# A change to a kernel

A Trainium2 kernel in raw Bass. Each change is traced through the code before it is run; then its result is given, and at the end why.

## The inputs

From the reference program:

~~~python
D_MODEL = 1024
BATCH = 1
SEQ = 256
DEPTH = 2
N_A_LAYERS = DEPTH // 2
N_B_LAYERS = DEPTH - N_A_LAYERS
MLSTM_HEADS = 4
MLSTM_INNER = 2 * D_MODEL
MLSTM_HEAD_DIM = MLSTM_INNER // MLSTM_HEADS
CONV_WIDTH = 4
MLSTM_CHUNK = 128
ATTN_HEADS = 16
ATTN_HEAD_DIM = D_MODEL // ATTN_HEADS
MOBA_BLOCK = 256
MOBA_TOPK = 3
MOBA_QCHUNK = 32
N_EXPERTS = 16
N_GROUPS = 4
EXPERTS_PER_GROUP = N_EXPERTS // N_GROUPS
MOE_TOPK = 2
D_FF_EXPERT = 512
MOE_ROW_BLOCK = 256
DEEPNORM_ALPHA = (2.0 * DEPTH) ** 0.25
DEEPNORM_BETA = (8.0 * DEPTH) ** -0.25
LN_EPS = 1e-5
N_MOD_PER_LAYER = 6
D_FF = 2816
FFN_RESID = 0.5
EPS = 1e-6
GM_WIDTH = 512
GM_GROUPS = 4
GM_GROUP_DIM = GM_WIDTH // GM_GROUPS
GM_CHUNK = 128
MLA_HEADS = 8
MLA_Q_RANK = 384
MLA_KV_RANK = 256
MLA_NOPE = 64
MLA_ROPE = 32
MLA_QK_DIM = MLA_NOPE + MLA_ROPE
MLA_V = 64
MLA_WIDTH = MLA_HEADS * MLA_V
ROPE_THETA = 10000.0
Q_BLOCK = 128
SSD_HEADS = 8
SSD_HEAD_DIM = 64
SSD_INNER = SSD_HEADS * SSD_HEAD_DIM
SSD_GROUPS = 2
def setup_inputs(seed=0):
    out = dict(first_inputs(seed))
    for name, value in second_inputs(seed + 1).items():
        if name != "x":
            out[name + "_2"] = value
    return out
def setup_inputs(seed=0):
    import zlib
    import numpy as np
    out = dict(_drawn_inputs(seed))
    spreads = {}
    factors = {'a_gn_g': 8.0,
     'a_skip': 8.0,
     'gm_v_norm_2': 7.39,
     'mla_q_norm_2': 8.0,
     'mla_kv_norm_2': 5.56,
     'mla_q_gain_2': 8.0,
     'mla_k_gain_2': 8.0,
     'ssd_conv_b_2': 3.019}
    for name, (base, spread) in spreads.items():
        noise = np.random.default_rng([zlib.crc32(name.encode()), seed]).standard_normal(out[name].shape)
        drawn = base * np.exp(spread * noise) if base else spread * noise
        out[name] = __import__('jax').numpy.asarray(drawn.astype(out[name].dtype))
    for name, factor in factors.items():
        out[name] = (out[name] * factor).astype(out[name].dtype)
    return out
~~~

## The kernel

This version passes the check below. Parts that the changes do not touch are left out, as marked.

~~~python
from contextlib import ExitStack
import numpy as np
import concourse.bass as bass
from concourse import mybir
F32 = mybir.dt.float32
F32R = mybir.dt.float32r
I32 = mybir.dt.int32
ALU = mybir.AluOpType
ACT = mybir.ActivationFunctionType
AX = mybir.AxisListType
P = 128
T = 256
TT = T // P
D = 1024
DC = D // P
DEPTH = 2
# ... lines 17 to 25 left out
CONV = 4
PAD = CONV - 1
# ... lines 28 to 34 left out
GMW = 512
GMG = 4
QR = 384
KVR = 256
MH = 8
NOPE = 64
ROPE = 32
HR = ROPE // 2
QK = NOPE + ROPE
MV = 64
SH = 8
SHD = 64
SI = SH * SHD
SG = 2
XBC = SI + 2 * SG * P
O_U, O_V, O_CQ, O_CKV, O_KR = 0, GMW, 2 * GMW, 2 * GMW + QR, 2 * GMW + QR + KVR
O_Z = O_KR + ROPE
O_XBC = O_Z + SI
# ... lines 53 to 84 left out
        self.sem, self.seen = sem, {}
    def upto(self, who, n=1):
        self.seen[who] = self.seen.get(who, 0) + n
        return self.seen[who]
def build(nc, A, out):
    ctx = ExitStack()
    with ctx:
# ... lines 92 to 97 left out
        H = sb("H", [P, DC, T])
# ... lines 99 to 102 left out
        SQ = sb("SQ", [P, DC, T])
        pcol = sb("pcol", [P, 4, P])
        ident = sb("ident", [P, P])
        ones = sb("ones", [P, P])
        upper = sb("upper", [P, TT, T])
        neg_st = sb("neg_st", [P, TT, T])
        neg_qk = sb("neg_qk", [P, TT, T])
# ... lines 110 to 113 left out
        gmw = sb("gmw", [P, DEPTH, GMG, P])
        bsb = sb("bsb", [P, DEPTH, GMG, P])
# ... lines 116 to 130 left out
        eps_rms = sb("eps_rms", [P, 1])
        one_c = sb("one_c", [P, 1])
        nrm = sb("nrm", [P, 2, T])
        sm = sb("sm", [P, 540])
# ... lines 135 to 155 left out
        def view(off, *shape, parts=P):
            n = int(np.prod(shape))
            v = arena[0:parts, off:off + n]
            if len(shape) == 2:
                return v.rearrange("p (a b) -> p a b", a=shape[0])
            if len(shape) == 3:
                return v.rearrange("p (a b c) -> p a b c", a=shape[0], b=shape[1])
            return v
        col = {}
        for t, rows in enumerate(TABLE):
# ... lines 166 to 169 left out
        def vec(name, i):
            t, r = col[name]
            return pcol[:, t, r + i:r + i + 1]
# ... lines 173 to 191 left out
        h_ready = Signal(sem("h_ready"))
# ... lines 193 to 199 left out
        pad_cleared = Signal(sem("pad_cleared"))
# ... lines 201 to 237 left out
        vsq_ready = Signal(sem("vsq_ready"))
        vn_ready = Signal(sem("vn_ready"))
        sp_ready = Signal(sem("sp_ready"))
        qksq_ready = Signal(sem("qksq_ready"))
# ... lines 242 to 244 left out
        lat_ready = Signal(sem("lat_ready"))
# ... lines 246 to 259 left out
        def bank_of(name):
            return bank[uses[name] % 4]
        def full(name):
            k = uses[name]
            return bank_full[k % 4], k // 4 + 1
        def drained(name):
            k = uses[name]
            return bank_drained[k % 4], k // 4 + 1
# ... lines 268 to 346 left out
        yA, yB, yC = (view(1024 * i, 4, T) for i in range(3))
        zs = view(3072, 4, T)
        xb = view(4096, 8, PAD + T)
        xv = view(6168, 8, T)
        us = view(8216, 4, T)
        vn = view(9240, TT, GMW)
        cq = view(10264, 3, T)
        ckv = view(11032, 2, T)
        krs = view(11544, TT, ROPE)
        wT = view(11608, GMG, P)
# ... lines 357 to 359 left out
        Kt = view(O2 + 1536, TT, MH, QK)
        qksq = view(O2 + 3072, 1536)
# ... lines 362 to 373 left out
        def _(pe):
            mm = nc.tensor.matmul
            def fill(name):
                k = len(uses)
                uses[name] = k
                if k >= 4:
                    pe.wait_ge(bank_drained[k % 4], k // 4)
                return bank[k % 4]
            def filled(name, ins):
                ins.then_inc(bank_full[uses[name] % 4], 1)
# ... lines 384 to 390 left out
            def used_by(name):
                freed[-1] = full(name)
            def product(name, w, rhs, fresh=None, part=P):
                b = fill(name)
                n = w.shape[1]
                for k in range(n):
                    if fresh is not None:
                        pe.wait_ge(fresh.sem, fresh.upto("pe"))
                    last = mm(b[0:part, 0:T], w[:, k, :], rhs[:, k, :], start=(k == 0), stop=(k == n - 1))
                filled(name, last)
# ... lines 401 to 417 left out
            def column_sums(name, src, n, fresh=None, moved=None):
                b = fill(name)
                for k in range(n):
                    if fresh is not None:
                        pe.wait_ge(fresh.sem, fresh.upto("pe"))
                    if moved is not None:
                        pe.wait_ge(*drained(f"{moved}{k}"))
                    last = mm(b[:, 0:T], ones[:, :], src[:, k, :], start=(k == 0), stop=(k == n - 1))
                filled(name, last)
# ... lines 427 to 636 left out
            def moe(l):
# ... lines 638 to 648 left out
                def unit(i, odd, n, k, cols):
                    u = u0 + PAIR_UNITS * odd + n
                    pe.wait_ge(w_landed[u % WSLOTS], i * (48 * 2 * PAIR_UNITS // WSLOTS) + 48 * (u // WSLOTS + 1))
                    return wring[:, u % WSLOTS, 0:k * cols].rearrange("p (k n) -> p k n", k=k)
# ... lines 653 to 738 left out
            def attention(tag, heads, q_of, k_of, v_of):
                def scores(h):
                    b = fill(f"{tag}.s{h}")
                    mm(b[:, 0:P], q_of(h)[:, 0:P], k_of(h)[:, 0:P], start=True, stop=True)
                    filled(f"{tag}.s{h}", mm(b[:, T:2 * T], q_of(h)[:, P:T], k_of(h), start=True, stop=True))
                def turn(h):
                    pe.wait_ge(prob_ready.sem, prob_ready.upto("pe"))
                    b = fill(f"{tag}.p{h}")
                    E = Es[h % 3]
                    nc.tensor.transpose(b[:, 0:P], E[:, 0, 0:P], ident[:, :])
                    nc.tensor.transpose(b[:, P:T], E[:, 1, 0:P], ident[:, :])
                    filled(f"{tag}.p{h}", nc.tensor.transpose(b[:, T + P:2 * T], E[:, 1, P:T], ident[:, :]))
                def values(h):
                    pe.wait_ge(*drained(f"{tag}.p{h}"))
                    b = fill(f"{tag}.o{h}") if h % 2 == 0 else bank_of(f"{tag}.o{h - 1}")
                    r = 64 * (h % 2)
                    mm(b[r:r + 64, 0:T], v_of(h, 0), PTs[h % 2][:, 0, :], start=True, stop=False)
                    last = mm(b[r:r + 64, P:T], v_of(h, 1), PTs[h % 2][:, 1, P:T], start=False, stop=True)
                    if h % 2:
                        filled(f"{tag}.o{h - 1}", last)
                for it in range(heads + 3):
                    if it < heads:
                        scores(it)
                    if 2 <= it < heads + 2:
                        turn(it - 2)
                    if it >= 3:
                        values(it - 3)
# ... lines 766 to 802 left out
            routing(1)
            moe(1)
            layer_norm("ln11")
            for l in range(DEPTH):
                rms_norm(f"f1{l}")
                swiglu(f"f1{l}")
                rms_norm(f"mx{l}")
# ... lines 810 to 832 stand in the diff
                    product(f"{t}ckv{m}", w[:, :, m * P:(m + 1) * P], H)
# ... lines 834 to 847 stand in the diff
                b = fill(f"{t}dt")
                for i in range(TT):
                    for k in range(DC):
                        last = mm(b[:, i * SH:(i + 1) * SH], H[:, k, i * P:(i + 1) * P], w[:, k, 512:512 + SH],
# ... lines 852 to 875 stand in the diff
                    for g in range(2):
                        token_major(f"{t}q{i}.{g}", i, w[:, :, g * 4 * QK:(g + 1) * 4 * QK], cq, 4 * QK)
                used_by(f"{t}q1.1")
                w = unit("ukv", KVR // P, MH * (NOPE + MV))
                pe.wait_ge(lat_ready.sem, lat_ready.upto("pe"))
                for i in range(TT):
# ... lines 882 to 887 stand in the diff
                        b = fill(f"{t}{name}{c}")
                        for h in range(2):
                            for i in range(TT):
# ... lines 891 to 896 stand in the diff
                attention(f"{t}mla", MH, lambda h: QT[0:QK, h, :], lambda h: KT[0:QK, h, :],
                          lambda h, i: Vt[:, i, h * MV:(h + 1) * MV])
                pe.wait_ge(conv_ready.sem, conv_ready.upto("pe", 8))
                for i in range(TT):
                    b = fill(f"{t}xs{i}")
                    for c in range(4):
                        last = nc.tensor.transpose(b[:, c * P:(c + 1) * P], xv[:, c, i * P:(i + 1) * P], ident[:, :])
# ... lines 904 to 964 left out
        def _(act):
            f = nc.scalar.activation
            def evac(name, dst, src=None, func=ACT.Copy, last=True, **kw):
                act.wait_ge(*full(name))
                ins = f(dst, bank_of(name)[0:dst.shape[0], 0:T] if src is None else src, func, **kw)
                if last:
                    ins.then_inc(drain_sem(name), 1)
# ... lines 972 to 978 left out
            with nc.allow_non_contiguous_dma(reason="small tables"):
# ... lines 980 to 986 left out
                act.dma_start(gmw[:, :, :, :], A["gm_w_s_2"].rearrange("l g t s -> t l g s")).then_inc(small_landed, 16)
                act.dma_start(bsb[:, :, :, :], A["gm_b_s_2"].partition_broadcast(P)).then_inc(small_landed, 16)
# ... lines 989 to 997 left out
            f(cT[:, :, :], pcol[:, t, r:r + DC].unsqueeze(2).broadcast_to([P, DC, 32]), ACT.Silu).then_inc(c_ready, 1)
# ... lines 999 to 1003 left out
            def conv_silu(m, dst, bias, n):
                act.wait_ge(conv_summed.sem, conv_summed.upto("act"))
                f(dst[:, m, :], dst[:, m, :], ACT.Silu, bias=vec(bias, n)).then_inc(conv_ready.sem, 1)
            act.wait_ge(pad_cleared.sem, pad_cleared.upto("act"))
# ... lines 1008 to 1021 left out
            def softplus_tail(e, u):
                act.wait_ge(abs_ready.sem, abs_ready.upto("act"))
                f(e, e, ACT.Exp, scale=-1.0).then_inc(aexp_ready.sem, 1)
                act.wait_ge(plus_one.sem, plus_one.upto("act"))
                f(u, u, ACT.Ln).then_inc(ln_ready.sem, 1)
            ucol = sm[:, 0:TT * NH]
            for h in range(NH):
# ... lines 1029 to 1048 left out
                f(W[:, 1, P:T], W[:, 1, P:T], ACT.Exp, bias=ucol[:, NH + h:NH + h + 1]).then_inc(wexp_ready.sem, 1)
            act.wait_ge(hc_ready.sem, hc_ready.upto("act"))
            f(hsq, hm, ACT.Square).then_inc(hsq_ready.sem, 1)
            evac(f"gvar{NH - 1}", nrm[:, 0, :], func=ACT.Sqrt, scale=1.0 / DH, bias=eps_ln[:, :])
            def high(phase, q):
# ... lines 1054 to 1058 left out
                if q >= WBUFS:
                    act.wait_ge(*full(tiles[q - WBUFS][0]))
                f(part_tile(wt_hi, phase, q).bitcast(F32R), raw_tile(phase, q), ACT.Copy).then_inc(wt_hi_ready, 1)
            def squares(fresh, moved=None):
                for k in range(DC):
                    if moved is None:
                        act.wait_ge(fresh.sem, fresh.upto("act"))
                    else:
                        act.wait_ge(*drained(f"{moved}{k}"))
                    f(SQ[:, k, :], X[:, k, :], ACT.Square).then_inc(squared.sem, 1)
# ... lines 1069 to 1074 left out
            def routing(l):
                act.wait_ge(*drained(f"logits{l}"))
                f(sm[:, 32:64], sm[:, 32:64], ACT.Exp).then_inc(router_exp.sem, 1)
# ... lines 1078 to 1080 left out
            def moe(l):
                for n in range(2):
                    evac(f"xg{l}.{n}", XG[:, 4 * n:4 * n + 4, :].rearrange("p k s -> p (k s)"), bank_of(f"xg{l}.{n}")[:, :])
                def move(i, odd, step, dst, func=ACT.Copy):
                    act.wait_ge(*pair_full(l, i, odd, step))
                    f(dst, pair_bank(l, i, odd, step)[:, :], func).then_inc(pair_drain_sem(l, i, odd, step), 1)
# ... lines 1087 to 1096 left out
                with act.If(flag > 0):
# ... lines 1098 to 1103 left out
                    with act.Fori(0, NE) as e:
                        for n in range(FE // HB):
                            act.wait_ge(over_up[l], e * (FE // HB) + n + 1)
                            f(sg_o, bank[1][:, 0:T], ACT.Silu).then_inc(over_silu[l], 1)
            def swiglu(tag, n):
# ... lines 1109 to 1114 left out
                def step(i, j, ahead=2):
                    k = k0 + j
                    act.wait_ge(bank_full[k % 4], i + k // 4 + 1)
                    f(sg[:, j % 2, :], bank[k % 4][:, 0:T], ACT.Silu).then_inc(silu_ready.sem, 1)
# ... lines 1119 to 1126 left out
                for k in range(DC):
                    act.wait_ge(h_ffn_ready.sem, h_ffn_ready.upto("act"))
                    f(h_hi[:, k, :].bitcast(F32R), H[:, k, :], ACT.Copy).then_inc(h_hi_ready.sem, 1)
# ... lines 1130 to 1142 left out
            def attention(tag, heads, o):
                def exps(h):
                    act.wait_ge(score_ready.sem, score_ready.upto("act"))
                    S, E, c = Ss[h % 2], Es[h % 3], 64 + 8 * (h % 2)
                    f(E[:, 0, 0:P], S[:, 0, 0:P], ACT.Exp, bias=sm[:, c:c + 1], accum_out=sm[:, c + 2:c + 3])
                    f(E[:, 1, :], S[:, 1, :], ACT.Exp, bias=sm[:, c + 1:c + 2], accum_out=sm[:, c + 3:c + 4]) \
                        .then_inc(prob_exp.sem, 1)
                def turned(h):
                    name = f"{tag}.p{h}"
                    evac(name, PTs[h % 2][:, 0, :], last=False)
                    evac(name, PTs[h % 2][:, 1, P:T], bank_of(name)[:, T + P:2 * T])
                for it in range(heads + 3):
                    if it < heads:
                        exps(it)
                    if 2 <= it < heads + 2:
                        turned(it - 2)
                    if it >= 4 and it % 2 == 0:
                        evac(f"{tag}.o{it - 4}", o[:, (it - 4) // 2, :])
# ... lines 1161 to 1175 left out
            attention("moba", AH, oa)
            layer_norm("ln10")
            routing(1)
            moe(1)
            layer_norm("ln11")
            for l in range(DEPTH):
                rms_norm(f"f1{l}")
# ... lines 1183 to 1196 stand in the diff
                for m in range(2):
                    evac(f"{t}ckv{m}", ckv[:, m, :], last=False)
# ... lines 1199 to 1214 stand in the diff
                             bank_of(f"{t}q{i}.{g}")[:, 0:4 * QK])
                qkb = [sm[:, 96:112], sm[:, 112:128]]
                for n, src in enumerate((Qt, Kt)):
                    if n:
                        for i in range(TT):
                            for g in range(2):
                                b = bank_of(f"{t}kv{i}.{g}")[:, :].rearrange("p (h d) -> p h d", h=4)
                                evac(f"{t}kv{i}.{g}", Kt[:, i, 4 * g:4 * g + 4, 0:NOPE], b[:, :, 0:NOPE], last=False)
                                evac(f"{t}kv{i}.{g}", Vt[:, i, 4 * g * MV:(4 * g + 4) * MV].rearrange("p (h d) -> p h d", h=4),
                                     b[:, :, NOPE:NOPE + MV])
                    if n:
                        act.wait_ge(qksq_ready.sem, qksq_ready.upto("act"))
                    for i in range(TT):
# ... lines 1228 to 1244 stand in the diff
                    evac(f"{t}ss{h}", Eh[h % 2][:, 0, :], last=False, func=ACT.Exp)
                    evac(f"{t}ss{h}", Eh[h % 2][:, 1, P:T], b[:, T + P:2 * T], func=ACT.Exp)
                    f(x_hi[:, h, :].bitcast(F32R), H[:, h, :], ACT.Copy).then_inc(x_hi_ready.sem, 1)
                    if h >= SH - 2:
                        high(f"merge{l}", h - (SH - 2))
                for c in range(4):
                    act.wait_ge(yz_ready.sem, yz_ready.upto("act"))
                    f(SQ[:, c, :], yC[:, c, :], ACT.Square).then_inc(ysilu_ready.sem, 1)
# ... lines 1253 to 1256 left out
                for n in range(NB):
                    for m in range(DC):
# ... lines 1259 to 1261 left out
                        if m == 0:
                            if n == 0:
                                act.wait_ge(sp_ready.sem, sp_ready.upto("act"))
                            elif n == 1:
                                for h in range(0, MH, 2):
                                    act.wait_ge(*drained(f"{t}mla.o{h}"))
                            else:
                                act.wait_ge(yc_ready.sem, yc_ready.upto("act"))
                            if n:
                                act.wait_ge(*full(f"{t}br{n - 1}.{DC - 1}"))
                            f(y_hi[:, :, :].bitcast(F32R), (yA, yB, yC)[n], ACT.Copy).then_inc(y_hi_ready.sem, 1)
# ... lines 1273 to 1287 left out
        def _(dve):
            v = nc.vector
            tt, ts, stt = v.tensor_tensor, v.tensor_scalar, v.scalar_tensor_tensor
            steps = [0]
            def link(ins):
                ins.then_inc(dve_steps, 1)
                steps[0] += 1
                dve.wait_ge(dve_steps, steps[0])
            def moved(name, ins):
                ins.then_inc(drain_sem(name), 1)
            def rows(ap, n):
                return ap.unsqueeze(1).broadcast_to([ap.shape[0], n, ap.shape[1]])
            def each(ap, n):
                return ap.unsqueeze(2).broadcast_to([ap.shape[0], ap.shape[1], n])
            for t, entries in enumerate(TABLE):
                n = sum(m for _, m in entries)
                dve.wait_ge(*full(f"table{t}"))
                moved(f"table{t}", v.tensor_copy(pcol[:, t, 0:n], bank_of(f"table{t}")[:, 0:n]))
            for kk in range(DC // 2):
                dve.wait_ge(*full(f"x{kk}"))
# ... lines 1308 to 1313 left out
            v.memset(xm[:, :, 0:PAD], 0.0).then_inc(pad_cleared.sem, 1)
            dve.wait_ge(pad_cleared.sem, pad_cleared.upto("dve"))
            def ada(n):
                dve.wait_ge(*full(f"adaT{n}"))
                src = bank_of(f"adaT{n}")[:, :].rearrange("p (m g c) -> p m g c", m=4, g=4)[:, :, :, 0]
# ... lines 1319 to 1336 left out
            def scale_residual():
                dve.wait_ge(h_ready.sem, h_ready.upto("dve", DC))
# ... lines 1339 to 1341 left out
            def conv(src, dst, m, taps):
                link(ts(dst[:, m, :], src[:, m, 0:T], taps[0], None, ALU.mult))
                for j in range(1, CONV):
                    ins = stt(dst[:, m, :], src[:, m, j:j + T], taps[j], dst[:, m, :], ALU.mult, ALU.add)
                    if j < CONV - 1:
                        link(ins)
                ins.then_inc(conv_summed.sem, 1)
# ... lines 1349 to 1358 left out
            def log1p_exp(e, u, d, z):
# ... lines 1360 to 1362 left out
                ts(z, d, 0.0, None, ALU.is_equal).then_inc(plus_one.sem, 1)
# ... lines 1364 to 1373 left out
            stt(lrow[7], lrow[1], -1.0, lrow[1], ALU.mult, ALU.max).then_inc(abs_ready.sem, 1)
# ... lines 1375 to 1571 left out
            def swiglu(tag, n):
# ... lines 1573 to 1595 left out
                for k in range(DC):
                    dve.wait_ge(h_hi_ready.sem, h_hi_ready.upto("dve"))
                    tt(h_lo[:, k, :].bitcast(F32R), H[:, k, :], h_hi[:, k, :], ALU.subtract).then_inc(h_lo_ready.sem, 1)
# ... lines 1599 to 1610 left out
            def attention(tag, heads, score):
                for i in range(2):
                    last = v.memset(Ss[i][:, 0, P:T], NEG)
                link(last)
                def scores(h):
                    name, c, S = f"{tag}.s{h}", 64 + 8 * (h % 2), Ss[h % 2]
                    dve.wait_ge(*full(name))
                    b = bank_of(name)
                    score(h, S[:, 0, 0:P], b[:, 0:P], 0, P)
                    moved(name, score(h, S[:, 1, :], b[:, T:2 * T], 1, T))
                    dve.wait_ge(*drained(name))
                    link(v.tensor_reduce(sm[:, c + 4:c + 6], S, AX.X, ALU.max))
                    ts(sm[:, c:c + 2], sm[:, c + 4:c + 6], -1.0, None, ALU.mult).then_inc(score_ready.sem, 1)
                def normed(h):
                    c, E = 64 + 8 * (h % 2), Es[h % 3]
                    dve.wait_ge(prob_exp.sem, prob_exp.upto("dve"))
                    link(v.reciprocal(sm[:, c + 6:c + 8], sm[:, c + 2:c + 4]))
                    ts(E[:, 0, 0:P], E[:, 0, 0:P], sm[:, c + 6:c + 7], None, ALU.mult)
                    ts(E[:, 1, :], E[:, 1, :], sm[:, c + 7:c + 8], None, ALU.mult).then_inc(prob_ready.sem, 1)
                for it in range(heads + 1):
                    if it < heads:
                        scores(it)
                    if it >= 1:
                        normed(it - 1)
            def rotary_angles():
# ... lines 1636 to 1655 left out
                ts(cs, cs, lim, -lim, ALU.min, ALU.max).then_inc(rope_in.sem, 1)
# ... lines 1657 to 1663 left out
            for k in range(DC):
                ts(H2[:, k, :], X[:, k, :], kvmod(1, k), kvmod(0, k), ALU.mult, ALU.add).then_inc(h2_ready.sem, 1)
# ... lines 1666 to 1676 left out
            def half_step(tag):
                swiglu(tag, done[0] // STEPS)
                done[0] += STEPS
                dve.wait_ge(down_done.sem, done[0])
                for m in range(DC):
                    stt(X[:, m, :], ysum(m), 0.5, X[:, m, :], ALU.mult, ALU.add).then_inc(x_ready.sem, 1)
            for l in range(DEPTH):
                rms_norm(f"f1{l}", "ffn1", l, h_ffn_ready)
                half_step(f"f1{l}")
                rms_norm(f"mx{l}", "mix", l, h_ready)
# ... lines 1687 to 1729 stand in the diff
                    ss = sm[:, 96 + 16 * n:112 + 16 * n]
                    dve.wait_ge(qkss_ready.sem, qkss_ready.upto("dve"))
                    v.tensor_reduce(ss, qksq.rearrange("p (h d) -> p h d", d=QK), AX.X, ALU.add).then_inc(qkstd_ready.sem, 1)
                    dve.wait_ge(qkstd_ready.sem, qkstd_ready.upto("dve", 2))
                    link(v.reciprocal(ss, ss))
                    flat = src.rearrange("p i h d -> p (i h) d")
                    link(tt(flat, flat, each(ss, QK), ALU.mult))
                    link(tt(flat, flat, rows(gainb[:, n, l, :], TT * MH), ALU.mult))
                    for i in range(TT):
                        x1, x2 = src[:, i, :, NOPE:NOPE + HR], src[:, i, :, NOPE + HR:QK]
                        cs, sn = rows(trig[:, 0, i, :], MH), rows(trig[:, 1, i, :], MH)
                        for a, (x, c) in enumerate(((x1, cs), (x2, sn), (x2, cs), (x1, sn))):
                            last = tt(rt[a][:, i, :, :], x, c, ALU.mult)
                    link(last)
                    x1, x2 = src[:, :, :, NOPE:NOPE + HR], src[:, :, :, NOPE + HR:QK]
# ... lines 1745 to 1756 stand in the diff
                                          bank_of(f"{t}xs{i}")[:, :].rearrange("p (h d) -> p h d", h=SH),
                                          each(dtv[:, i, :], SHD), ALU.mult))
                for g in range(SG):
                    dve.wait_ge(*full(f"{t}cb{g}"))
                    b = bank_of(f"{t}cb{g}")
                    tt(CB[g][:, 0, :], b[:, 0:T], upper[:, 0, :], ALU.mult)
                    moved(f"{t}cb{g}", tt(CB[g][:, 1, P:T], b[:, T + P:2 * T], upper[:, 1, P:T], ALU.mult))
# ... lines 1764 to 1769 left out
                def output(c):
                    name = f"{t}y{2 * c}"
                    dve.wait_ge(*full(name))
                    moved(name, stt(yC[:, c, :], xv[:, c, :], dsk[:, l, c:c + 1], bank_of(name)[:, 0:T], ALU.mult, ALU.add))
                    dve.wait_ge(*drained(name))
                    tt(yC[:, c, :], yC[:, c, :], zs[:, c, :], ALU.mult).then_inc(yz_ready.sem, 1)
# ... lines 1776 to 1797 left out
                for n in range(NB):
# ... lines 1799 to 1805 left out
                    for m in range(DC):
                        name, gate = f"{t}br{n}.{m}", sig[n % 2][:, m, :]
                        dve.wait_ge(*full(name))
# ... lines 1809 to 1822 left out
                for m in range(DC):
                    dve.wait_ge(*full(f"{t}o{m}"))
# ... lines 1825 to 1830 left out
        def _(sp):
            nxt = [0]
            def slot_free(u):
                if u >= WSLOTS:
                    sp.wait_ge(*freed[u - WSLOTS])
            def load(tag, *pieces):
                u = nxt[0]
                nxt[0] += 1
                assert tags[u] == tag, (tags[u], tag)
                slot_free(u)
                o = 0
                for n, (src, k) in enumerate(pieces):
                    cols = src.shape[1]
                    inc = 48 - 16 * (len(pieces) - 1) if n == 0 else 16
                    sp.dma_start(wring[:, u % WSLOTS, o:o + k * cols].rearrange("p (k n) -> p k n", k=k),
                                 src.rearrange("(k p) n -> p k n", p=P)).then_inc(w_landed[u % WSLOTS], inc)
                    o += k * cols
            def ada(n):
                load(f"ada{n}", (A["w_ada"][:, n * 512:(n + 1) * 512], DC))
            def swiglu(tag, sources):
                u0, d0 = nxt[0], freed[nxt[0]][1] - 1
                assert tags[u0] == f"{tag}.0"
                def step(i, j):
# ... lines 1854 to 1859 left out
                    sp.dma_start(wring[:, u, 2 * o:2 * o + D], wd).then_inc(w_landed[u], 16)
# ... lines 1861 to 1864 left out
                with sp.Fori(1, turns) as i:
                    for j in range(BODY):
                        sp.wait_ge(w_lo_ready[2], i * BODY + (d0 + j + 1 - BODY))
                        step(i, j)
                for j in range(rest):
                    sp.wait_ge(w_lo_ready[2], turns * BODY + d0 + j + 1 - BODY)
                    step(turns, j)
                nxt[0] += STEPS
            def moe(l):
# ... lines 1874 to 1876 left out
                def pair(i, odd):
                    for n in range(PAIR_UNITS):
# ... lines 1879 to 1881 left out
                        else:
                            back, of = divmod(n - WSLOTS, PAIR_UNITS)
                            sp.wait_ge(*pair_full(l, i, odd + back, ("g", "u", "d1")[of // 2]))
                        src, e = mats[n // 2], 2 * odd + n % 2
# ... lines 1886 to 1892 left out
                sp.wait_ge(flagged, l + 1)
                flag = sp.value_load(over_flag[0:1, l:l + 1], min_val=0, max_val=1)
                with sp.If(flag > 0):
                    sp.wait_ge(*freed[nxt[0] - 1])
# ... lines 1897 to 1902 left out
                    with sp.Fori(1, NE) as e:
                        sp.wait_ge(over_down[l], e * (FE // HB))
                        expert(bass.ds(e, 1))
                    sp.wait_ge(over_down[l], NE * (FE // HB))
# ... lines 1907 to 1925 left out
            for name, src, o in (("k", A["b_w_kv"], 0), ("v", A["b_w_kv"], D), ("q", A["b_wq"][0], 0)):
                for n in range(2):
                    load(f"b{name}{n}", (src[:, o + n * 512:o + (n + 1) * 512], DC))
            for n in range(2):
                load(f"bo{n}", (A["b_wo"][0][:, n * 512:(n + 1) * 512], DC))
            moe(1)
# ... lines 1932 to 1942 stand in the diff
                        load(f"{t}g{n}.{hf}", (w[:, o:o + 512], DC))
                    load(f"{t}br{n}", (A["w_branch_2"][l, n], 4))
                for hf in range(2):
                    load(f"{t}o{hf}", (A["w_out_2"][l][:, hf * 512:(hf + 1) * 512], DC))
                swiglu(f"f2{l}", ffn(A["ffn2_w_in_2"][l], A["ffn2_w_out_2"][l]))
            assert nxt[0] == len(tags)
            for i in range(TT):
                for hf in range(2):
                    sp.wait_ge(*drained(f"out{i}.{hf}"))
            sp.dma_start(out[0].rearrange("(i p) d -> p i d", p=P), xo).then_inc(out_landed, 16)
            sp.wait_ge(out_landed, 16)
# ... lines 1954 to 1957 left out
            def link(ins):
                ins.then_inc(pool_steps, 1)
                n_steps[0] += 1
                pool.wait_ge(pool_steps, n_steps[0])
# ... lines 1962 to 2008 left out
~~~

## The check

Each version is built for the chip and then run in the instruction-level simulator with its race detector on. The run must end, and the outputs must be finite and agree with the reference within bounds. A version can fail by a data race, a semaphore race, a deadlock, NaN or inf, wrong values, a read of memory that it has not written, or a refusal by the build. The simulator fills memory that was never written with NaN and refuses most reads of bytes that still belong to an earlier tile. The race detector takes semaphore waits and drains, with what follows from them, as order. Queue order serves between TensorE's matmuls and transposes, except in the row-tile case below; on another engine it does not order a compute instruction's write after an earlier compute instruction's read, whatever the distance. It also counts as data races, when nothing orders them, two engines on one PSUM bank and 32-partition quadrant, reads included; two matmuls from different row tiles of one tiling mode into one bank and quadrant; and two Pool instructions in which different Q7 cores both read or both write the same 16 partitions, the cores being counted from each operand's start partition. A wait on an engine's compute instruction covers its earlier compute instructions. Most reads of SBUF or PSUM bytes last written under another tensor's name are refused, padding included.

## Change 1, to the kernel above

~~~diff
--- before.py
+++ after.py
@@ -810,23 +810,15 @@
                 t = f"m{l}."
                 def unit(tag, k, n):
                     return weights(t + tag)[:, 0:k * n].rearrange("p (k n) -> p k n", k=k)
-                w = unit("u", DC, GMW)
-                for m in range(4):
-                    product(f"{t}u{m}", w[:, :, m * P:(m + 1) * P], H, h_ready if m == 0 else None)
-                used_by(f"{t}u3")
                 def token_major(name, i, w, src, n):
                     b = fill(name)
                     for k in range(w.shape[1]):
                         last = mm(b[:, 0:n], src[:, k, i * P:(i + 1) * P], w[:, k, :],
                                   start=(k == 0), stop=(k == w.shape[1] - 1))
                     filled(name, last)
-                w = unit("v", DC, GMW)
-                for i in range(TT):
-                    token_major(f"{t}v{i}", i, w, H, GMW)
-                used_by(f"{t}v1")
                 w = unit("cq", DC, QR)
                 for m in range(QR // P):
-                    product(f"{t}cq{m}", w[:, :, m * P:(m + 1) * P], H)
+                    product(f"{t}cq{m}", w[:, :, m * P:(m + 1) * P], H, h_ready if m == 0 else None)
                 used_by(f"{t}cq2")
                 w = unit("ckv", DC, KVR + ROPE)
                 for m in range(KVR // P):
@@ -834,14 +826,16 @@
                 for i in range(TT):
                     token_major(f"{t}kr{i}", i, w[:, :, KVR:KVR + ROPE], H, ROPE)
                 used_by(f"{t}kr1")
-                w = unit("z", DC, SI)
-                for m in range(4):
-                    product(f"{t}z{m}", w[:, :, m * P:(m + 1) * P], H)
-                used_by(f"{t}z3")
                 w = unit("xbc0", DC, 512)
                 for m in range(4):
                     product(f"{t}xbc{m}", w[:, :, m * P:(m + 1) * P], H)
                 used_by(f"{t}xbc3")
+                for m in range(3):
+                    pe.wait_ge(*drained(f"{t}cq{m}"))
+                column_sums(f"{t}cqms", SQ, 3)
+                for m in range(2):
+                    pe.wait_ge(*drained(f"{t}ckv{m}"))
+                column_sums(f"{t}ckvms", SQ[:, 3:5, :], 2)
                 w = unit("xbc1", DC, 512 + SH)
                 for m in range(4):
                     product(f"{t}xbc{4 + m}", w[:, :, m * P:(m + 1) * P], H)
@@ -852,24 +846,6 @@
                                   start=(k == 0), stop=(k == DC - 1))
                 filled(f"{t}dt", last)
                 used_by(f"{t}dt")
-                for m in range(3):
-                    pe.wait_ge(*drained(f"{t}cq{m}"))
-                column_sums(f"{t}cqms", SQ, 3)
-                for m in range(2):
-                    pe.wait_ge(*drained(f"{t}ckv{m}"))
-                column_sums(f"{t}ckvms", SQ[:, 3:5, :], 2)
-                b = fill(f"{t}wT")
-                for g in range(GMG):
-                    last = nc.tensor.transpose(b[:, g * P:(g + 1) * P], gmw[:, l, g, :], ident[:, :])
-                filled(f"{t}wT", last)
-                pe.wait_ge(*drained(f"{t}wT"))
-                pe.wait_ge(vn_ready.sem, vn_ready.upto("pe"))
-                for g in range(GMG):
-                    b = fill(f"{t}sp{g}")
-                    for i in range(TT):
-                        last = mm(b[:, i * P:(i + 1) * P], vn[:, i, g * P:(g + 1) * P], wT[:, g, :],
-                                  start=True, stop=True)
-                    filled(f"{t}sp{g}", last)
                 w = unit("uq", QR // P, MH * QK)
                 pe.wait_ge(lat_ready.sem, lat_ready.upto("pe"))
                 for i in range(TT):
@@ -882,6 +858,18 @@
                     for g in range(2):
                         token_major(f"{t}kv{i}.{g}", i, w[:, :, g * 512:(g + 1) * 512], ckv, 512)
                 used_by(f"{t}kv1.1")
+                b = fill(f"{t}wT")
+                for g in range(GMG):
+                    last = nc.tensor.transpose(b[:, g * P:(g + 1) * P], gmw[:, l, g, :], ident[:, :])
+                filled(f"{t}wT", last)
+                w = unit("u", DC, GMW)
+                for m in range(4):
+                    product(f"{t}u{m}", w[:, :, m * P:(m + 1) * P], H)
+                used_by(f"{t}u3")
+                w = unit("v", DC, GMW)
+                for i in range(TT):
+                    token_major(f"{t}v{i}", i, w, H, GMW)
+                used_by(f"{t}v1")
                 for name, src in (("qT", Qt), ("kT", Kt)):
                     pe.wait_ge(qkrot_ready.sem, qkrot_ready.upto("pe"))
                     for c in range(MH // 2):
@@ -891,6 +879,18 @@
                                 o = h * T + i * P
                                 last = nc.tensor.transpose(b[0:QK, o:o + P], src[:, i, 2 * c + h, :], ident[:, :])
                         filled(f"{t}{name}{c}", last)
+                w = unit("z", DC, SI)
+                for m in range(4):
+                    product(f"{t}z{m}", w[:, :, m * P:(m + 1) * P], H)
+                used_by(f"{t}z3")
+                pe.wait_ge(*drained(f"{t}wT"))
+                pe.wait_ge(vn_ready.sem, vn_ready.upto("pe"))
+                for g in range(GMG):
+                    b = fill(f"{t}sp{g}")
+                    for i in range(TT):
+                        last = mm(b[:, i * P:(i + 1) * P], vn[:, i, g * P:(g + 1) * P], wT[:, g, :],
+                                  start=True, stop=True)
+                    filled(f"{t}sp{g}", last)
                 for name in ("qT", "kT"):
                     for c in range(MH // 2):
                         pe.wait_ge(*drained(f"{t}{name}{c}"))
@@ -1183,14 +1183,6 @@
                 swiglu(f"f1{l}", 2 * l)
                 rms_norm(f"mx{l}")
                 t = f"m{l}."
-                for m in range(4):
-                    evac(f"{t}u{m}", us[:, m, :], func=ACT.Gelu)
-                for i in range(TT):
-                    evac(f"{t}v{i}", vn[:, i, :], bank_of(f"{t}v{i}")[:, :], ACT.Gelu)
-                for i in range(TT):
-                    act.wait_ge(*drained(f"{t}v{i}"))
-                    last = f(qksq[:, i * GMW:(i + 1) * GMW], vn[:, i, :], ACT.Square, accum_out=sm[:, 80 + i:81 + i])
-                last.then_inc(vsq_ready.sem, 1)
                 for m in range(3):
                     evac(f"{t}cq{m}", cq[:, m, :], last=False)
                     evac(f"{t}cq{m}", SQ[:, m, :], func=ACT.Square)
@@ -1199,16 +1191,13 @@
                     evac(f"{t}ckv{m}", SQ[:, 3 + m, :], func=ACT.Square)
                 for i in range(TT):
                     evac(f"{t}kr{i}", krs[:, i, :], bank_of(f"{t}kr{i}")[:, 0:ROPE])
+                act.wait_ge(pad_cleared.sem, pad_cleared.upto("act"))
                 for m in range(4):
-                    evac(f"{t}z{m}", zs[:, m, :], func=ACT.Silu)
-                act.wait_ge(pad_cleared.sem, pad_cleared.upto("act"))
-                for m in range(8):
                     evac(f"{t}xbc{m}", xb[:, m, PAD:PAD + T])
-                act.wait_ge(vsq_ready.sem, vsq_ready.upto("act"))
-                f(sm[:, 80:82], sm[:, 80:82], ACT.Sqrt, scale=1.0 / GMW, bias=eps_rms[:, :]).then_inc(vsq_ready.sem, 1)
-                vsq_ready.upto("act")
                 evac(f"{t}cqms", nrm[:, 0, :], func=ACT.Sqrt, scale=1.0 / QR, bias=eps_rms[:, :])
                 evac(f"{t}ckvms", nrm[:, 1, :], func=ACT.Sqrt, scale=1.0 / KVR, bias=eps_rms[:, :])
+                for m in range(4, 8):
+                    evac(f"{t}xbc{m}", xb[:, m, PAD:PAD + T])
                 for i in range(TT):
                     for g in range(2):
                         evac(f"{t}q{i}.{g}", Qt[:, i, 4 * g:4 * g + 4, :].rearrange("p h d -> p (h d)"),
@@ -1228,17 +1217,34 @@
                         for g in range(2):
                             act.wait_ge(*drained(f"{t}{'kv' if n else 'q'}{i}.{g}"))
                     f(qksq, src.rearrange("p i h d -> p (i h d)"), ACT.Square).then_inc(qkss_ready.sem, 1)
+                    if n:
+                        for m in range(2):
+                            evac(f"{t}u{m}", us[:, m, :], func=ACT.Gelu)
                     act.wait_ge(qkstd_ready.sem, qkstd_ready.upto("act"))
                     f(qkb[n], qkb[n], ACT.Sqrt, scale=1.0 / QK, bias=eps_rms[:, :]).then_inc(qkstd_ready.sem, 1)
                     qkstd_ready.upto("act")
+                for m in range(2, 4):
+                    evac(f"{t}u{m}", us[:, m, :], func=ACT.Gelu)
+                softplus_tail(sm[:, 144:160], sm[:, 160:176])
+                for i in range(TT):
+                    evac(f"{t}v{i}", vn[:, i, :], bank_of(f"{t}v{i}")[:, :], ACT.Gelu)
+                squares_of_v = view(0, TT, GMW)
+                for i in range(TT):
+                    act.wait_ge(*drained(f"{t}v{i}"))
+                    last = f(squares_of_v[:, i, :], vn[:, i, :], ACT.Square, accum_out=sm[:, 80 + i:81 + i])
+                last.then_inc(vsq_ready.sem, 1)
+                act.wait_ge(vsq_ready.sem, vsq_ready.upto("act"))
+                f(sm[:, 80:82], sm[:, 80:82], ACT.Sqrt, scale=1.0 / GMW, bias=eps_rms[:, :]).then_inc(vsq_ready.sem, 1)
+                vsq_ready.upto("act")
                 for name, dst in (("qT", QT), ("kT", KT)):
                     for c in range(MH // 2):
                         evac(f"{t}{name}{c}", dst[0:QK, 2 * c:2 * c + 2, :],
                              bank_of(f"{t}{name}{c}")[0:QK, :].rearrange("p (h t) -> p h t", h=2))
-                attention(f"{t}mla", MH, yB)
+                for m in range(4):
+                    evac(f"{t}z{m}", zs[:, m, :], func=ACT.Silu)
                 for m in range(8):
                     conv_silu(m, xv, "conv_b2", 8 * l + m)
-                softplus_tail(sm[:, 144:160], sm[:, 160:176])
+                attention(f"{t}mla", MH, yB)
                 for h in range(SH):
                     act.wait_ge(*full(f"{t}ss{h}"))
                     b = bank_of(f"{t}ss{h}")
@@ -1687,43 +1693,30 @@
                 t = f"m{l}."
                 v.memset(xb[:, :, 0:PAD], 0.0).then_inc(pad_cleared.sem, 1)
                 dve.wait_ge(pad_cleared.sem, pad_cleared.upto("dve"))
-                dve.wait_ge(vsq_ready.sem, vsq_ready.upto("dve", 2))
-                link(v.reciprocal(sm[:, 80:82], sm[:, 80:82]))
-                for i in range(TT):
-                    last = ts(vn[:, i, :], vn[:, i, :], sm[:, 80 + i:81 + i], None, ALU.mult)
-                last.then_inc(vn_ready.sem, 1)
                 x8, a8, u8 = sm[:, 128:144], sm[:, 144:160], sm[:, 160:176]
                 dtv, da = sm[:, 416:432].rearrange("p (i h) -> p i h", i=TT), sm[:, 432:448].rearrange("p (i h) -> p i h", i=TT)
+                for name, src, n, gain, r in (("cq", cq, 3, "qn", 0), ("ckv", ckv, 2, "kvn", 1)):
+                    dve.wait_ge(*drained(f"{t}{name}ms"))
+                    link(v.reciprocal(nrm[:, r, :], nrm[:, r, :]))
+                    for m in range(n):
+                        last = stt(src[:, m, :], src[:, m, :], vec(gain, l * n + m), nrm[:, r, :], ALU.mult, ALU.mult)
+                    last.then_inc(lat_ready.sem, 1)
+                for i in range(TT):
+                    dve.wait_ge(*drained(f"{t}kr{i}"))
+                    last = v.tensor_copy(Kt[:, i, :, NOPE:QK], rows(krs[:, i, :], MH))
+                last.then_inc(qksq_ready.sem, 1)
                 dve.wait_ge(*full(f"{t}dt"))
                 moved(f"{t}dt", tt(x8.rearrange("p (i h) -> p i h", i=TT),
                                    bank_of(f"{t}dt")[:, 0:TT * SH].rearrange("p (i h) -> p i h", i=TT),
                                    rows(dtb[:, l, :], TT), ALU.add))
                 dve.wait_ge(*drained(f"{t}dt"))
                 stt(a8, x8, -1.0, x8, ALU.mult, ALU.max).then_inc(abs_ready.sem, 1)
-                for name, src, n, gain, r in (("cq", cq, 3, "qn", 0), ("ckv", ckv, 2, "kvn", 1)):
-                    dve.wait_ge(*drained(f"{t}{name}ms"))
-                    link(v.reciprocal(nrm[:, r, :], nrm[:, r, :]))
-                    for m in range(n):
-                        last = stt(src[:, m, :], src[:, m, :], vec(gain, l * n + m), nrm[:, r, :], ALU.mult, ALU.mult)
-                    last.then_inc(lat_ready.sem, 1)
+                for m in range(8):
+                    dve.wait_ge(*drained(f"{t}xbc{m}"))
+                    conv(xb, xv, m, [vec("conv_w2", (l * CONV + j) * 8 + m) for j in range(CONV)])
                 dve.wait_ge(*full(f"{t}wT"))
                 moved(f"{t}wT", tt(wT, bank_of(f"{t}wT")[:, :].rearrange("p (g t) -> p g t", g=GMG),
                                    rows(upper[:, 0, 0:P], GMG), ALU.mult))
-                for g in range(GMG):
-                    dve.wait_ge(*full(f"{t}sp{g}"))
-                    moved(f"{t}sp{g}", stt(yA[:, g, :].rearrange("p (i t) -> p i t", i=TT),
-                                           bank_of(f"{t}sp{g}")[:, 0:T].rearrange("p (i t) -> p i t", i=TT),
-                                           vec("gmv", l * GMG + g), rows(bsb[:, l, g, :], TT), ALU.mult, ALU.add))
-                    dve.wait_ge(*drained(f"{t}sp{g}"))
-                    last = tt(yA[:, g, :], yA[:, g, :], us[:, g, :], ALU.mult)
-                last.then_inc(sp_ready.sem, 1)
-                for i in range(TT):
-                    dve.wait_ge(*drained(f"{t}kr{i}"))
-                    last = v.tensor_copy(Kt[:, i, :, NOPE:QK], rows(krs[:, i, :], MH))
-                last.then_inc(qksq_ready.sem, 1)
-                for m in range(8):
-                    dve.wait_ge(*drained(f"{t}xbc{m}"))
-                    conv(xb, xv, m, [vec("conv_w2", (l * CONV + j) * 8 + m) for j in range(CONV)])
                 if l == 0:
                     dve.wait_ge(rope_ready.sem, rope_ready.upto("dve"))
                 for n, src in enumerate((Qt, Kt)):
@@ -1745,12 +1738,25 @@
                     tt(x1, rt[0], rt[1], ALU.subtract)
                     tt(x2, rt[2], rt[3], ALU.add).then_inc(qkrot_ready.sem, 1)
                 dve.wait_ge(qkrot_ready.sem, qkrot_ready.upto("dve", 2))
-                attention(f"{t}mla", MH, lambda h, dst, b, i, n: stt(dst, b, QK ** -0.5, neg_qk[:, i, 0:n], ALU.mult, ALU.add))
                 dve.wait_ge(abs_ready.sem, abs_ready.upto("dve"))
                 log1p_exp(a8, u8, sm[:, 176:192], sm[:, 400:416])
                 link(stt(sm[:, 416:432], x8, 0.0, u8, ALU.max, ALU.add))
                 dve.wait_ge(consts_derived, 1)
                 link(tt(da, dtv, rows(alb[:, l, :], TT), ALU.mult))
+                dve.wait_ge(vsq_ready.sem, vsq_ready.upto("dve", 2))
+                link(v.reciprocal(sm[:, 80:82], sm[:, 80:82]))
+                for i in range(TT):
+                    last = ts(vn[:, i, :], vn[:, i, :], sm[:, 80 + i:81 + i], None, ALU.mult)
+                last.then_inc(vn_ready.sem, 1)
+                for g in range(GMG):
+                    dve.wait_ge(*full(f"{t}sp{g}"))
+                    moved(f"{t}sp{g}", stt(yA[:, g, :].rearrange("p (i t) -> p i t", i=TT),
+                                           bank_of(f"{t}sp{g}")[:, 0:T].rearrange("p (i t) -> p i t", i=TT),
+                                           vec("gmv", l * GMG + g), rows(bsb[:, l, g, :], TT), ALU.mult, ALU.add))
+                    dve.wait_ge(*drained(f"{t}sp{g}"))
+                    last = tt(yA[:, g, :], yA[:, g, :], us[:, g, :], ALU.mult)
+                last.then_inc(sp_ready.sem, 1)
+                attention(f"{t}mla", MH, lambda h, dst, b, i, n: stt(dst, b, QK ** -0.5, neg_qk[:, i, 0:n], ALU.mult, ALU.add))
                 for i in range(TT):
                     dve.wait_ge(*full(f"{t}xs{i}"))
                     moved(f"{t}xs{i}", tt(xdt[:, i, :].rearrange("p (h d) -> p h d", h=SH),
@@ -1932,11 +1938,13 @@
             for l in range(DEPTH):
                 swiglu(f"f1{l}", ffn(A["ffn1_w_in_2"][l], A["ffn1_w_out_2"][l]))
                 t, w = f"m{l}.", A["w_in_2"][l]
-                for tag, o, n in (("u", O_U, GMW), ("v", O_V, GMW), ("cq", O_CQ, QR), ("ckv", O_CKV, KVR + ROPE),
-                                  ("z", O_Z, SI), ("xbc0", O_XBC, 512), ("xbc1", O_XBC + 512, 512 + SH)):
+                for tag, o, n in (("cq", O_CQ, QR), ("ckv", O_CKV, KVR + ROPE), ("xbc0", O_XBC, 512),
+                                  ("xbc1", O_XBC + 512, 512 + SH)):
                     load(t + tag, (w[:, o:o + n], DC))
                 load(t + "uq", (A["mla_w_uq_2"][l], QR // P))
                 load(t + "ukv", (A["mla_w_ukv_2"][l], KVR // P))
+                for tag, o in (("u", O_U), ("v", O_V), ("z", O_Z)):
+                    load(t + tag, (w[:, o:o + 512], DC))
                 for n in range(NB):
                     for hf in range(2):
                         o = O_G + n * D + hf * 512
~~~

### Trace

1. The hunks, in order.
- PE, first: `u` and `v` products leave the head. `cq0` takes `h_ready`.
- PE, second: `z` leaves. `cqms`/`ckvms` move between `xbc3` and `xbc4`.
- PE, third: the old `cqms`, `ckvms`, `wT` and `sp` blocks leave from after `dt`.
- PE, fourth: `wT`, `u`, `v` are placed after `kv1.1`.
- PE, fifth: `z` and `sp` are placed after the `qT`/`kT` transposes.
- ACT: `u`, `v`, the v squares, `z` and the `vsq_ready` steps move later. The v squares go to `view(0, TT, GMW)` instead of `qksq`. The `xbc` evacuations split 4+4 around `cqms`/`ckvms`. `softplus_tail` and `conv_silu` move ahead of `attention`.
- DVE: lat norms, `kr` copies, dt and conv come first, then `wT`, the Qt/Kt loop, log1p, vn, sp and attention.
- SP: the load order becomes cq, ckv, xbc0, xbc1, uq, ukv, u, v, z.

2. Weights. PE asks for cq, ckv, xbc0, xbc1, uq, ukv, u, v, z, and SP loads the same nine in that order. `assert tags[u] == tag` compares them; how `tags` is filled is left out. Each `used_by` names the last product of its own unit. The order agrees.

3. `h_ready`. `product(..., H, h_ready if m == 0 else None)` makes 8 waits of one each, as `w.shape[1]` is DC = 8. It now sits on the first PE reader of H, `cq0`; later readers follow it on the PE. The removed wait is replaced.

4. PSUM ring. `fill` waits `bank_drained[k % 4]` for `k // 4`, so use k needs use k-4 drained. Numbered from cq0 = 0, the PE order is: cq 0-2, ckv 3-4, kr 5-6, xbc0-3 7-10, cqms 11, ckvms 12, xbc4-7 13-16, dt 17, q 18-21, kv 22-25, wT 26, u 27-30, v 31-32, qT 33-36, kT 37-40, z 41-44, sp 45-48. The absolute start only rotates the banks; the k-4 relation holds.

5. First trips. cqms (11) needs xbc0 (7), which ACT evacuates after `pad_cleared`; DVE gives that with its first memset of the layer. xbc4 (13) needs cq-side uses long drained and xbc2 (9). xbc6 (15) needs cqms (11); ACT evacuates cqms before xbc4, so that is ready. Correction on xbc4: its only bank need is use 9, xbc2. dt (17) needs xbc4 (13), which ACT drains. No cycle so far.

6. Middle trips. q0.0 (18) needs xbc5 (14), and PE waits `lat_ready`, which DVE gives after `drained(cqms)`; both were evacuated on ACT. q1.1 (21) needs dt (17): DVE drains dt after lat and the kr copies, and kr was evacuated earlier by ACT. kv0.0 to kv1.1 (22-25) need q (18-21), which ACT evacuates straight after xbc7. All of these advance.

7. Does wT (26) advance? `b = fill(f"{t}wT")` needs use 22, `kv0.0`, drained. The kv drains are in ACT's loop, under `if n:`, so in the trip n = 1: `evac(f"{t}kv{i}.{g}", Vt[...], ...)` is the one that increments. No other printed line drains kv.

8. What stands in front of ACT's trip n = 1? Trip n = 0: it waits for the q drains, does `f(qksq, ..., ACT.Square).then_inc(qkss_ready.sem, 1)`, skips the u evacuations because `if n` is false, and then runs `act.wait_ge(qkstd_ready.sem, qkstd_ready.upto("act"))`. That increment is DVE's `v.tensor_reduce(ss, ...).then_inc(qkstd_ready.sem, 1)` for n = 0. ACT's own increment comes only after this wait, so it cannot satisfy it. DVE accounts for two per trip (`upto("dve", 2)`) and ACT for one wait plus one own increment, so the count is not one ahead.

9. What stands in front of that reduce on DVE? The new DVE order is lat, kr copies, dt, abs, conv 0..7, then `dve.wait_ge(*full(f"{t}wT"))` and the multiply into `wT`, then `rope_ready` for l = 0, then the Qt/Kt loop. The conv trips need the xbc drains, which ACT has done by then, so DVE reaches the wT wait. `full(wT)` is incremented by the last of PE's four transposes, after `fill(wT)`.

10. Closing the ring: PE at `fill(wT)` waits for ACT's drain of kv0.0; ACT in trip n = 0 waits for DVE's reduce; DVE waits for PE's wT. Could any one leave early? PE is an in-order stream, and the wait stands before the transposes. ACT's evacuations of kv cannot precede its wait. DVE's wT wait precedes the loop. In the old order wT came right after ckvms and before q, so its bank need was not kv. The cycle occurs at l = 0 whatever the timing.

11. Remaining places, briefly. `squares_of_v` spans arena 0..1023, exactly yA; DVE writes yA after its `vsq_ready` wait, which follows the squares. `sm[:, 80:82]` lies just above attention's slots, whose top is 64 + 8 + 7 = 79. `softplus_tail` needs `abs_ready`, which DVE gives before conv, and its `plus_one` wait needs DVE's log1p after the loop; ACT reaches it after finishing both trips. u0 and u1 evacuate before ACT's n = 1 qkstd wait, which frees banks for the PE. The arena users in omitted lines cannot be checked. None of these is reached before the stall or displaces it.

12. Weighing. The three-engine cycle of steps 7 to 10 is certain on every schedule and rests on printed lines only. No earlier fault appeared in steps 2 to 6. The forecast is that the run stops with PE, ACT and DVE each waiting on another in the first layer of the mixer.

Verdict before the run: it deadlocks (chance of passing: 3 in 100).

### Result

The version deadlocked.

~~~text
DeadlockException: Deadlock detected!
simulate(): machine quiescent with 23 timeline(s) still parked — deadlock:
  core 0 I-11942: parked on SemWait { wait: SyncWait { sync_type: semaphore, id: 193, ant_name: Some("qkstd_ready"), wait_mode: sem_ge_imm, wait_value: Some(1), wait_reg: None }, receive_overhead_ns: 8 }
  core 0 I-15086: parked on SemWait { wait: SyncWait { sync_type: semaphore, id: 107, ant_name: Some("bank_full3"), wait_mode: sem_ge_imm, wait_value: Some(111), wait_reg: None }, receive_overhead_ns: 7 }
  core 0 I-17386: parked on SemWait { wait: SyncWait { sync_type: semaphore, id: 107, ant_name: Some("bank_full3"), wait_mode: sem_ge_imm, wait_value: Some(112), wait_reg: None }, receive_overhead_ns: 0 }
[cut]
~~~

## Trying a fix

Steps 7 to 10 found it. The parked wait for `qkstd_ready` at 1 is ACT's in trip n = 0. `bank_full3` at 111 fits DVE's `full(wT)`; 112 is use 30, `u3`, four after `wT` in that bank, likely SP's slot wait. PE's own wait lies beyond the cut.

~~~diff
--- before.py
+++ after.py
@@ -1715,7 +1715,4 @@
                     dve.wait_ge(*drained(f"{t}xbc{m}"))
                     conv(xb, xv, m, [vec("conv_w2", (l * CONV + j) * 8 + m) for j in range(CONV)])
-                dve.wait_ge(*full(f"{t}wT"))
-                moved(f"{t}wT", tt(wT, bank_of(f"{t}wT")[:, :].rearrange("p (g t) -> p g t", g=GMG),
-                                   rows(upper[:, 0, 0:P], GMG), ALU.mult))
                 if l == 0:
                     dve.wait_ge(rope_ready.sem, rope_ready.upto("dve"))
@@ -1739,4 +1736,7 @@
                     tt(x2, rt[2], rt[3], ALU.add).then_inc(qkrot_ready.sem, 1)
                 dve.wait_ge(qkrot_ready.sem, qkrot_ready.upto("dve", 2))
+                dve.wait_ge(*full(f"{t}wT"))
+                moved(f"{t}wT", tt(wT, bank_of(f"{t}wT")[:, :].rearrange("p (g t) -> p g t", g=GMG),
+                                   rows(upper[:, 0, 0:P], GMG), ALU.mult))
                 dve.wait_ge(abs_ready.sem, abs_ready.upto("dve"))
                 log1p_exp(a8, u8, sm[:, 176:192], sm[:, 400:416])
~~~

DVE now reaches both reduces without `wT`, so ACT drains kv and PE fills `wT`. The new risk is `u3`, which needs `wT` drained; but ACT's second trip needs only `u0` and `u1`, so the rotation finishes and DVE drains `wT` before `softplus_tail` needs log1p. `sp` still waits for `drained(wT)`. Counts are unchanged. The remaining risk is unseen arena overlap of `us`, `vn`, `wT` or `zs` with the rotation or QT and KT buffers. Chance of passing: 76 in 100.

The patched version passed the check.

The run confirms that no stall, race or wrong value remains in the simulator; the patched version was not run on a chip. The patch cures the cycle and keeps every move of the change on the other engines. It gives up draining `wT` before the Qt/Kt loop, so `u3` cannot be filled until both rotations are done. Filling `wT` on PE ahead of `uq` is another place; no run tested it.

## Why change 1 failed

The deciding rule comes from the code: a cycle of in-order streams stalls when each increment in it stands behind its own engine's wait. Before the change `wT` followed `ckvms` and its bank needed only `xbc7`, which ACT drained ahead of the loop; that protected the same DVE lines. A chip would hang too (not run): the Trainium skill's hang page names unsatisfiable semaphore waits as a cause.

The trace in hindsight. The forecast was right, and by the real cause. Steps 7 to 10 decided it and hold; the counts in steps 4 to 6 recompute. Step 2 left the filling of `tags` open and step 11 the arena users in omitted lines. The failing run stopped before it could settle step 11, but the patched version keeps those placements and passed the check.

To carry over. When a PSUM ring's fills are reordered on one engine, find for each fill whose use k-4 has changed, moved or not, which use must now be drained. Then follow the draining engine back through its earlier waits, across the other engines too, to see whether any needs the result of that fill or of anything that the filling engine issues after it.
